# A change to a kernel

A Trainium2 kernel in raw Bass. Each change is traced through the code before it is run; then its result is given, and at the end why.

## The inputs

From the reference program:

~~~python
D_MODEL = 1024
BATCH = 1
SEQ = 256
DEPTH = 2
N_META = 16
N_A_LAYERS = DEPTH // 2
N_B_LAYERS = DEPTH - N_A_LAYERS
N_HEADS = 8
HEAD_DIM = D_MODEL // N_HEADS
N_KV_HEADS = 2
GROUP = N_HEADS // N_KV_HEADS
ROPE_THETA = 500000.0
IDX_HEADS = 4
IDX_DIM = 64
INDEX_TOPK = 256
Q_BLOCK = 128
PEER_HEADS = 8
PEER_QUERY_DIM = 256
PEER_HALF = PEER_QUERY_DIM // 2
N_KEYS = 128
N_EXPERTS = N_KEYS * N_KEYS
PEER_TOPK = 16
PEER_CHUNK = 128
RMS_EPS = 1e-6
A_Q = N_HEADS * HEAD_DIM
A_K = N_KV_HEADS * HEAD_DIM
A_V = N_KV_HEADS * HEAD_DIM
A_QI = IDX_HEADS * IDX_DIM
A_KI = IDX_DIM
A_WI = IDX_HEADS
A_COLS = A_Q + A_K + A_V + A_QI + A_KI + A_WI
A_SPLITS = [A_Q, A_Q + A_K, A_Q + A_K + A_V, A_Q + A_K + A_V + A_QI, A_Q + A_K + A_V + A_QI + A_KI]
kernel_name = "yoco_dsa_stickbreak_peer_meta"
_drawn_inputs = setup_inputs
def setup_inputs(seed: int = 0) -> dict:
    key = jax.random.key(seed)
    ks = jax.random.split(key, 20)
    f32 = jnp.float32
    hd = N_HEADS * HEAD_DIM
    def nrm(k, shape, scale):
        return jax.random.normal(k, shape, f32) * scale
    def gain(k, shape):
        return 1.0 + 0.02 * jax.random.normal(k, shape, f32)
    return {
        "x": nrm(ks[0], (BATCH, SEQ, D_MODEL), 1.0),
        "meta_tokens": nrm(ks[1], (N_META, D_MODEL), 1.0),
        "a_norm": gain(ks[2], (N_A_LAYERS, D_MODEL)),
        "a_w_in": nrm(ks[3], (N_A_LAYERS, D_MODEL, A_COLS), D_MODEL ** -0.5),
        "a_q_norm": gain(ks[4], (N_A_LAYERS, HEAD_DIM)),
        "a_k_norm": gain(ks[5], (N_A_LAYERS, HEAD_DIM)),
        "a_w_o": nrm(ks[6], (N_A_LAYERS, hd, D_MODEL), hd ** -0.5),
        "kv_norm": gain(ks[7], (D_MODEL,)),
        "kv_w": nrm(ks[8], (D_MODEL, 2 * N_KV_HEADS * HEAD_DIM), D_MODEL ** -0.5),
        "b_norm": gain(ks[9], (N_B_LAYERS, D_MODEL)),
        "b_w_q": nrm(ks[10], (N_B_LAYERS, D_MODEL, hd), D_MODEL ** -0.5),
        "b_w_o": nrm(ks[11], (N_B_LAYERS, hd, D_MODEL), hd ** -0.5),
        "ffn_norm": gain(ks[12], (DEPTH, D_MODEL)),
        "peer_w_q": nrm(ks[13], (DEPTH, D_MODEL, PEER_HEADS * PEER_QUERY_DIM), D_MODEL ** -0.5),
        "peer_subkeys": nrm(ks[14], (DEPTH, 2, N_KEYS, PEER_HALF), PEER_HALF ** -0.5),
        "peer_u": nrm(ks[15], (DEPTH, N_EXPERTS, D_MODEL), D_MODEL ** -0.5),
        "peer_v": nrm(ks[16], (DEPTH, N_EXPERTS, D_MODEL), 0.1),
    }
def setup_inputs(seed=0):
    import zlib
    import numpy as np
    out = dict(_drawn_inputs(seed))
    spreads = {}
    factors = {'a_q_norm': 8.0, 'a_k_norm': 8.0, 'kv_norm': 4.544, 'b_norm': 8.0, 'ffn_norm': 5.525}
    for name, (base, spread) in spreads.items():
        noise = np.random.default_rng([zlib.crc32(name.encode()), seed]).standard_normal(out[name].shape)
        drawn = base * np.exp(spread * noise) if base else spread * noise
        out[name] = __import__('jax').numpy.asarray(drawn.astype(out[name].dtype))
    for name, factor in factors.items():
        out[name] = (out[name] * factor).astype(out[name].dtype)
    return out
~~~

## The kernel

This version passes the check below. Parts that the changes do not touch are left out, as marked.

~~~python
from contextlib import ExitStack
import concourse.bass as bass
from concourse import mybir
F32 = mybir.dt.float32
U32 = mybir.dt.uint32
ALU = mybir.AluOpType
ACT = mybir.ActivationFunctionType
AX = mybir.AxisListType
P = 128
D = 1024
KC = D // P
META = 16
# ... lines 13 to 17 left out
HEADS = 8
# ... lines 19 to 40 left out
XC = META + P
class Chain:
    def __init__(self, eng, sem):
        self.eng, self.sem, self.n = eng, sem, 0
# ... lines 45 to 52 left out
def build(nc, x, meta, a_norm, a_w_in, a_q_norm, a_k_norm, a_w_o, kv_norm, kv_w, b_norm, b_w_q, b_w_o,
# ... lines 54 to 56 left out
    with ExitStack() as ctx:
        def sb(name, cols, dt=F32, rows=P):
            return ctx.enter_context(nc.sbuf_tensor(name, [rows, cols], dt))
        def sem(name):
            return ctx.enter_context(nc.semaphore(name))
        bank = ctx.enter_context(nc.psum_tensor("banks", [P, 8, 512], F32))
# ... lines 63 to 68 left out
        hx = hx_t[:, :].rearrange("p (i d) -> p i d", d=D)
        x1_t = sb("x_norm_T", KC * XC)
        xT = x1_t[:, :].rearrange("p (c n) -> p c n", n=XC)
        x2_t = sb("kv_norm_T", KC * XC)
        xT2 = x2_t[:, :].rearrange("p (c n) -> p c n", n=XC)
        qt_t = sb("queries_T", 2 * 4 * XC)
        QT = qt_t[:, :].rearrange("p (s m n) -> p s m n", s=2, n=XC)
        qm_t = sb("meta_queries_T", 2 * P)
        QM = qm_t[:, :].rearrange("p (c m) -> p c m", c=2)
        s_t = sb("scores", 9 * 2 * P)
        S0 = s_t[:, :].rearrange("p (h k) -> p h k", k=2 * P)
        xr_t = sb("x_rows", TILES * D)
        XR = xr_t[:, :].rearrange("p (i d) -> p i d", d=D)
# ... lines 82 to 88 left out
        SC, WK = e_t[:, 0:T], e_t[:, T:2 * T]
        R4 = r_t.rearrange("p (h k) -> p h k", k=T)
        C4 = R4
        q_t = [sb("q_T0", HEADS * META), sb("q_T1", HEADS * P), sb("q_T2", HEADS * P)]
        qT = [a[:, :].rearrange("p (h n) -> p h n", h=HEADS) for a in q_t]
# ... lines 94 to 97 left out
        oT = [a[:, :].rearrange("p (h n) -> p h n", h=HEADS) for a in o_t]
        oT = [oT[0], oT[1], oT[1]]
# ... lines 100 to 104 left out
        XH = sb("x_norm", D)
# ... lines 106 to 131 left out
        XSEL = sb("tokens_of_rows", META)
# ... lines 133 to 161 left out
        U_LATE = [wb_t[:, D * k:D * k + D] for k in range(WB)]
        V_LATE = [hx[:, 0, :], XR[:, 0, :], q_t[1][:, :], q_t[2][:, :], x2_t[:, 0:D], grow[:, :], XH[:, :], o_t[1][:, :]]
        s_x = [sem(f"s_x{i}") for i in range(TILES)]
        s_small = sem("s_small")
# ... lines 166 to 172 stand in the diff
        s_h0s = sem("s_h0s")
        s_h0S = sem("s_h0S")
        s_ev = sem("s_ev")
        s_grow = sem("s_grow")
# ... lines 177 to 188 left out
        s_xh = sem("s_xh")
        s_xhT = sem("s_xhT")
        s_xT = sem("s_xT")
        s_proj = sem("s_proj")
# ... lines 193 to 197 left out
        s_qkT = sem("s_qkT")
        s_qk = sem("s_qk")
# ... lines 200 to 213 left out
        s_pv = sem("s_pv")
        s_oT = sem("s_oT")
        s_wo = sem("s_wo")
        s_res = sem("s_res")
# ... lines 218 to 223 left out
        s_s = sem("s_s")
        s_S = sem("s_S")
# ... lines 226 to 228 left out
        s_dots = sem("s_dots")
# ... lines 230 to 237 left out
        NORM = {("a", 1): 0, ("a", 0): 1, ("a", 2): 2, ("f0", 1): 3, ("f0", 0): 4, ("f0", 2): 5,
                ("b", 0): 6, ("b", 1): 7, ("f1", 1): 8, ("b", 2): 9, ("f1", 2): 10}
        XTC = [2, 4, 6, 8, 10, 12, 14, 18, 20, 24, 26]
        GAIN = {"a": 0, "kv": 1, "b": 2, "f0": 3, "f1": 4}
        PARTS = {p: n + 1 for n, p in enumerate(((1, "x"), (0, "x"), (0, "k"), (1, "k"), (1, "qa"), (1, "qb"),
                                                 (2, "x"), (2, "k"), (2, "q"), (0, "q")))}
        EVICTED = {p: n + 1 for n, p in enumerate(((1, "x"), (0, "x"), (1, "qa"), (1, "qb"), (2, "x"), (2, "q"), (0, "q")))}
        COPIED = {0: 1, 1: 2, 2: 3}
        NORMED = {p: n + 1 for n, p in enumerate(((0, "k"), (1, "k"), (1, "qa"), (1, "qb"), (2, "k"), (2, "q"), (0, "q")))}
        INDEXED = {1: 1, 0: 2, 2: 3}
        TURNED = {p: n + 1 for n, p in enumerate(("x", "k", (1, "qa"), (1, "qb"), (2, "x"), (2, "k"), (2, "q"), (0, "q")))}
        WITH_Q = {(1, "qa"): 1, (1, "qb"): 2, (2, "q"): 3, (0, "q"): 4}
# ... lines 250 to 276 stand in the diff
                _place, _sem, _n, _ = BLOCKS[KEPT_FROM[_b]]
                BLOCKS.append((_place, _sem, _n, None))
                continue
            _until = {v: k for k, v in KEPT_FROM.items()}.get(_b, _b)
            if _b in KEPT_IN:
                _place, _sem = KEPT_IN[_b]
                _before = None
            else:
                _before, _k = slots.pop(slots.index(min(slots)))
                slots.append((_until, _k))
                _place, _sem = wb_t[:, D * _k:D * _k + D], s_wb[_k]
# ... lines 288 to 293 stand in the diff
        def turn_bank(l, i, g, j):
            return 2 - 2 * g + j if (l, i) == (0, 1) else (0, 4, 5)[j]
        def pv_bank(l, i, g):
# ... lines 297 to 309 left out
        def first_block(l, i, kind):
            at = {"wo": 0, "pq": 8} if l == 0 else {"kv": 0, "bq": 4, "wo": 12, "pq": 20}
            return STEPS[l, i] + at[kind]
        GROUPS = ([(0, 1, j) for j in range(8)] + [(0, 0, 0)] + [(0, 2, j) for j in range(8)] +
# ... lines 314 to 317 left out
        for _m in range(1, NG):
# ... lines 319 to 321 left out
        def place_of(r, slot0, first, late, landed):
# ... lines 323 to 325 left out
            turn, j = divmod(r - first, RING + len(late))
# ... lines 327 to 329 left out
            return ring[:, slot, :], s_ld[slot], 16 * (first // RING + turn + 1)
        def row_before(r, first, late):
            return r - RING if r < first else r - RING - len(late) if r >= first + len(late) else -1
        def u_place(r):
            return place_of(r, 0, U_FROM, U_LATE, s_lu)
# ... lines 335 to 341 stand in the diff
        X_ROWS = {(0, 1): 1, (0, 0): 2, (0, 2): 3, (1, 1): 4, (1, 2): 5}
        def half_work(l, i, g, slots):
            return [(k, name, l, i, g) for k, name in zip(slots, ("logits", "soft_a", "soft_b", "turn", "turned", "pv"))] + \
                ([(slots[2] + 1, "soft_c", l, i, g), (slots[2] + 2, "soft_d", l, i, g)] if l else [])
        def norm_work(k, kind, i):
            return [(k, "norm", kind, i), (k + 1, "xhT", kind, i), (k + 2, "xT", kind, i)]
        def blocks_work(name, what, blocks, slots):
            return [(k, name, *what, m) for m, k in zip(blocks, slots, strict=True)]
        def attention_a():
            wo, pq = ("wo", (0, 2)), ("pq", (0, 2))
            return ([(2, "pj", 2, "q"), (9, "pj", 0, "q")] +
                    [(k, "pick", 2, range(r, r + 1)) for k, r in zip((9, 10, 11, 12), range(4, 8))] +
# ... lines 354 to 381 stand in the diff
                work.setdefault(GROUPS[first + slot // 16], []).append((slot % 16, *what))
        def gaps(steps, n, slot):
            for k, name, *what in work.get(GROUPS[n], ()):
# ... lines 385 to 388 left out
        def _(sp):
            sp.dma_start(hx[:, 1, :], x[0, 0:P, :]).then_inc(s_x[1], 16)
            w_rows = a_w_in[0].rearrange("(c p) n -> p c n", p=P)
            def w_in(k, part):
                a, z = PCOLS[part]
                for hf in range(2):
                    c = slice(4 * hf, 4 * hf + 4)
                    w = w_q[:, c, a:z] if a < Q_COLS else w_r[:, c, a - Q_COLS:z - Q_COLS]
                    sp.dma_start(w, w_rows[:, c, a:z]).then_inc(s_win[2 * k + hf], 16)
            for n, g in enumerate((a_norm[0], kv_norm, b_norm[0], ffn_norm[0], ffn_norm[1])):
                sp.dma_start(g_rows[8 * n:8 * n + 8, :], g.rearrange("(c p) -> c p", p=P)).then_inc(s_small, 16)
            w_in(0, "x")
            sp.dma_start(sk_rows, peer_subkeys.rearrange("l c k d -> k (l c) d")).then_inc(s_sk, 16)
            sp.dma_start(hx[:META, 0, :], meta).then_inc(s_x[0], 16)
            for k, part in enumerate(("x", "k", "qa", "qb")):
                if k:
                    w_in(k, part)
                if part == "x":
                    sp.dma_start(RO[:META, 0, :], rope[0:META, :]).then_inc(s_rope, 16)
                    sp.dma_start(RO[:, 1:3, :], rope[META:T, :].rearrange("(i p) c -> p i c", p=P)).then_inc(s_rope, 16)
                    sp.dma_start(qg[:, :], a_q_norm.broadcast_to([P, P])).then_inc(s_rope, 16)
                    sp.dma_start(kg[:, :], a_k_norm.broadcast_to([P, P])).then_inc(s_rope, 16)
                if part == "k":
                    sp.dma_start(hx[:, 2, :], x[0, P:2 * P, :]).then_inc(s_x[2], 16)
            sp.dma_start(grow[:, :], ffn_norm[0:1].broadcast_to([P, D])).then_inc(s_grow, 16)
# ... lines 414 to 439 stand in the diff
            for i in (1, 2):
                sp.wait_ge(s_fin, FIN[1, i])
                sp.dma_start(out[0, (i - 1) * P:i * P, :], hx[:, i, :]).then_inc(s_out, 16)
            sp.wait_ge(s_out, 32)
        @block.gpsimd
        def _(pool):
# ... lines 446 to 461 left out
            pool.affine_select(out=BIAS0[:META, :], in_=BIAS0[:META, :], compare_op=ALU.is_ge,
                               fill=NEG, base=0, pattern=[[-1, META]], channel_multiplier=1).then_inc(s_const, 1)
# ... lines 464 to 466 left out
            pool.sem_inc(s_const, 1)
# ... lines 468 to 471 left out
            def u_rows_of(n, k):
                if k == 0:
                    pool.wait_ge(s_ids, n + 1)
                    if n == 0:
                        pool.wait_ge(s_proj, PARTS[2, "k"])
                r = 16 * n + k
                if r == U_FROM:
                    pool.wait_ge(s_wbu, len(STREAM))
                if row_before(r, U_FROM, U_LATE) >= 0:
                    pool.wait_ge(s_dots, row_before(r, U_FROM, U_LATE) + 1)
                gather(u_rows, IDS[n % 4], k, *u_place(r)[:2])
            def v_rows_of(n, k):
                if n == 0 and k < RING:
                    if k < RING - 1:
                        pool.wait_ge(s_wqu, k + 1)
                    else:
# ... lines 488 to 494 stand in the diff
                    pool.wait_ge(s_vused, row_before(r, V_FROM, V_LATE) + 1)
                gather(v_rows, IDS[n % 4], k, *v_place(r)[:2])
            for s in range(16 * NG + LAG):
# ... lines 498 to 502 left out
        def _(act):
            c = Chain(act, s_actc)
            A = act.activation
            def norm(kind, i):
# ... lines 507 to 515 left out
                else:
                    act.wait_ge(s_res, WO_CHUNK[0 if kind == "f0" else 1, i or 2] + 2)
                A(XH[:n, :], hx[:n, i, :], ACT.Square, accum_out=SSQ[:n, k:k + 1]).then_inc(s_ssq, 1)
# ... lines 519 to 521 left out
                A(XH[:n, :], hx[:n, i, :], ACT.Copy, scale=RS[:n, k:k + 1]).then_inc(s_xh, 1)
            def project(i, part):
                n, b, pj = NT[i], PBANK[i, part], PJ[i, part]
                act.wait_ge(s_proj, PARTS[i, part])
                if part == "q":
                    src, own = bank[:n, b:b + 2, :].rearrange("p b (h d) -> p (b h) d", d=P), hs if i else hs0
# ... lines 528 to 530 left out
                elif part == "k":
                    A(pj[:n, 8:10, :], bank[:n, b, 0:256].rearrange("p (h d) -> p h d", d=P), ACT.Copy)
                    A(V[:n, i, :], bank[:n, b, 256:512], ACT.Copy).then_inc(s_pjd, 1)
# ... lines 534 to 545 left out
            def qk(i, part):
                n, h0, h1 = NT[i], *HEAD_RANGE[part]
                act.wait_ge(s_hms, NORMED[i, part])
                own = hs0 if (i, part) == (0, "q") else hs
                A(own[:n, 20 + h0:20 + h1], own[:n, h0:h1], ACT.Sqrt).then_inc(s_hroot, 1)
            def qk_out(i, part):
                n, (h0, h1) = NT[i], HEAD_RANGE[part]
                act.wait_ge(s_qkT, TURNED[i, part])
                if part in ("qa", "qb"):
                    src = bank[:, 4 if part == "qa" else 5, :].rearrange("p (h n) -> p h n", n=n)
                else:
                    src = bank[:, 0:2, :].rearrange("p b (h n) -> p (b h) n", n=n) if n == P else \
                        bank[:, 0, :8 * n].rearrange("p (h n) -> p h n", n=n)
                A(qT[i][:, h0:h1, :], src, ACT.Copy).then_inc(s_qk, 1)
            def select(i):
                n, keys = NT[i], KEYS[i]
                act.wait_ge(s_idx, i)
                if i == 1:
                    src = bank[:n, 0:2, :].rearrange("p b (t k) -> p t b k", k=256)[:, :, :, :keys]
                    A(R4[:n, :, :keys].rearrange("p (t b) k -> p t b k", b=2), src, ACT.Relu, scale=IDX_SCALE).then_inc(s_relu, 1)
# ... lines 566 to 582 left out
            def turned(l, i, g):
                n, u = NT[i], 2 * ATT[l, i] + g
                act.wait_ge(s_PTp, u + 1)
                A(weights_at(l, i, g)[:n, i, :GROUP * n], bank[:n, turn_bank(l, i, g, i), :GROUP * n], ACT.Copy).then_inc(s_PT, 1)
                if (l, i, g) == (0, 1, 0):
                    A(weights_at(l, i, g)[:META, 0, :GROUP * n], bank[:META, turn_bank(l, i, g, 0), :GROUP * n], ACT.Copy).then_inc(s_PTd, 1)
            def pv(l, i, g):
                n, u = NT[i], 2 * ATT[l, i] + g
                act.wait_ge(s_pv, u + 1)
# ... lines 592 to 612 stand in the diff
                if i == 0:
                    A(S0[:, 8, :], bank[:, 0, 0:2 * P], ACT.Copy).then_inc(s_S, 1)
                    return
                if (l, i) != (0, 1):
                    prev = {(0, 2): 0, (1, 1): 9, (1, 2): 17}[l, i]
                    act.wait_ge(s_ids, prev + 2 * q + 2)
                if (l, i) == (0, 1):
                    act.wait_ge(s_rstd, NORM["f0", 1] + 1)
                    h, root = 1 if q == 0 else 0, RS[:, NORM["f0", 1]:NORM["f0", 1] + 1]
                    A(S0[:, 2 * q + h:2 * q + 2, :], bank[:, q % 2, 2 * P * h:].rearrange("p (h k) -> p h k", k=2 * P), ACT.Copy,
                      scale=root).then_inc(s_S, 1)
                    return
                A(S0[:, 2 * q:2 * q + 2, :], bank[:, q % 2, :].rearrange("p (h k) -> p h k", h=2), ACT.Copy).then_inc(s_S, 1)
            def first_head():
                act.wait_ge(s_wbu, first_block(0, 1, "pq") + 2)
                A(QT[:, 0, 0:2, 0:P], bank[:, 2, 0:2 * P].rearrange("p (m n) -> p m n", n=P), ACT.Copy).then_inc(s_h0, 1)
                act.wait_ge(s_h0s, 1)
                act.wait_ge(s_rstd, NORM["f0", 1] + 1)
                A(S0[:, 0, :], bank[:, 1, 0:2 * P], ACT.Copy, scale=RS[:, NORM["f0", 1]:NORM["f0", 1] + 1]).then_inc(s_h0S, 1)
            def kv(i, m):
                if m < 3:
                    return
                e = EVENTS[1, i, "kv", 0]
                act.wait_ge(s_wbu, first_block(1, i, "kv") + 4)
                a, w = (0, META + P) if i == 1 else (META + P, P)
                A(kT[:, :, a:a + w], bank[:, 2:4, :w], ACT.Copy).then_inc(s_ev, 1)
                if i == 1:
# ... lines 640 to 650 stand in the diff
            A(GE[:, 0:1], ones[:, 0:1], ACT.Sqrt)
            norm("a", 1)
            norm("a", 0)
            project(1, "x")
# ... lines 655 to 678 left out
            def gelu(n, half):
                a = slice(8 * half, 8 * half + 8)
                act.wait_ge(s_dots, 16 * n + 8 * half + 8)
# ... lines 682 to 684 left out
            def x_to_banks(w):
                first, _, (l, i), scores_before = X_BANKS[w]
                act.wait_ge(s_xr, X_ROWS[l, i])
                if scores_before:
                    act.wait_ge(s_S, SCORES[scores_before] + 1)
# ... lines 690 to 692 left out
            def diagonals(n, half):
                act.wait_ge(s_act, 2 * n + half + 1)
                w, own = (P, ident) if GROUPS[n][1] else (META, XSEL)
# ... lines 696 to 727 left out
        def _(dve):
            c = Chain(dve, s_dve)
            tt, ts, stt = dve.tensor_tensor, dve.tensor_scalar, dve.scalar_tensor_tensor
# ... lines 731 to 745 left out
            def xt(kind, i):
# ... lines 747 to 754 left out
                for hf in range(2):
                    dve.wait_ge(s_xhT, 2 * k + hf + 1)
                    src = bank[:, 4 + hf, :4 * n].rearrange("p (c n) -> p c n", n=n)
# ... lines 758 to 794 left out
            def qk(i, part, half=0):
# ... lines 796 to 803 left out
                own = hs0 if (i, part) == (0, "q") else hs
# ... lines 805 to 844 left out
            def select(i, rounds=range(TOPK // 8)):
# ... lines 846 to 852 left out
                for r in rounds:
                    src, dst = (SC, WK) if r % 2 == 0 else (WK, SC)
# ... lines 855 to 867 left out
            def soft_a(l, i, g):
# ... lines 869 to 872 left out
                if l == 0:
                    bias = BIAS[:n, :keys] if i else BIAS0[:n, :]
                    stt(z, logit_banks(l, i, g), SCALE, bias.unsqueeze(1).broadcast_to([n, GROUP, keys]),
                        ALU.mult, ALU.add).then_inc(s_zread, 1)
                    dve.wait_ge(s_zread, u + 1)
                    c.do(dve.reduce_max(red[:n, r:r + 4], z, AX.X))
                    tt(z, z, red[:n, r:r + 4].unsqueeze(2).broadcast_to([n, GROUP, keys]), ALU.subtract).then_inc(s_e1, 1)
# ... lines 880 to 883 left out
            def soft_b(l, i, g):
# ... lines 885 to 888 left out
                if l == 0:
                    c.do(dve.reduce_sum(red[:n, r + 4:r + 8], z, AX.X))
                    c.do(dve.reciprocal(red[:n, r + 8:r + 12], red[:n, r + 4:r + 8]))
                    tt(z, z, red[:n, r + 8:r + 12].unsqueeze(2).broadcast_to([n, GROUP, keys]), ALU.mult).then_inc(s_prob, 1)
# ... lines 893 to 897 left out
            def soft_c(l, i, g):
                n, keys = NT[i], KEYS[i]
                c.need()
                for h in range(GROUP):
                    ins = dve.tensor_tensor_scan(C4[:n, h, 0:keys][:, ::-1], ones[:n, :].broadcast_to([n, keys]),
                                                 E4[:n, h, 0:keys][:, ::-1], 0.0, ALU.mult, ALU.add)
                c.mark(ins)
            def soft_d(l, i, g):
                n, keys = NT[i], KEYS[i]
                z, cs = logits_at(l, i, g)[:n, :, :keys], C4[:n, :, :keys]
                mask = later(i, 1).unsqueeze(1).broadcast_to([n, GROUP, keys])
                c.need()
# ... lines 910 to 920 stand in the diff
                   "xrow": xrow}
            for i in (1, 0):
                norm("a", i)
# ... lines 924 to 1058 left out
        def _(pe):
            mm = pe.matmul
# ... lines 1061 to 1065 left out
            def xht(kind, i):
                k, n = NORM[kind, i], NT[i]
                src = XH[:n, :]
                if (kind, i) == ("f0", 1):
                    src = hx[:n, i, :]
                else:
                    pe.wait_ge(s_xh, k + 1)
                for hf in range(2):
# ... lines 1074 to 1077 left out
                    for m in range(4):
                        cc = 4 * hf + m
                        ins = put(bank[:, 4 + hf, m * n:m * n + n], src[:, P * cc:P * cc + P])
                    ins.then_inc(s_xhT, 1)
            def project(i, part, chunks=range(KC)):
                n, b = NT[i], PBANK[i, part]
                src, o = (xT, META) if i == 1 else (xT2, META if i else 0)
# ... lines 1085 to 1099 left out
                for cc in chunks:
                    if cc % 4 == 0 and (i, part) in ((1, "x"), (0, "k"), (1, "qa"), (1, "qb")):
                        pe.wait_ge(s_win[2 * ("x", "k", "qa", "qb").index(part) + cc // 4], 16)
                    cols = [(0, 512), (512, 1024)] if part == "q" else [(1792, 1856)] if (i, part) == (0, "x") else [PCOLS[part]]
# ... lines 1104 to 1120 left out
            def k_t(i):
# ... lines 1122 to 1124 left out
                if i == 2:
                    pe.wait_ge(s_S, 1)
# ... lines 1127 to 1132 left out
            def qk_t(i, part):
                n, pj, (h0, h1) = NT[i], PJ[i, part], HEAD_RANGE[part]
                pe.wait_ge(s_roped, NORMED[i, part])
                if (i, part) == (2, "q"):
                    pe.wait_ge(s_S, 2)
                    pe.wait_ge(s_qkd, KEPT[2, "k"])
                elif part == "q":
                    pe.wait_ge(s_qk, WITH_Q[2, "q"])
                else:
                    pe.wait_ge(s_xT, XTC[NORM["a", 2]])
# ... lines 1143 to 1147 left out
            def select(i):
# ... lines 1149 to 1152 left out
                for h in range(IDX_HEADS):
                    r = slice(64 * (h % 2), 64 * (h % 2) + 64)
                    dst = bank[:n, h % 2, 256 * (h // 2):256 * (h // 2) + keys] if i == 1 else bank[:n, (0, 1, 2, 6)[h], :keys]
                    ins = mm(dst, qiT[i][r, h // 2, :], kiT[r, :keys], start=True, stop=True)
                ins.then_inc(s_idx, 1)
            def logits(l, i, g):
                n, keys = NT[i], KEYS[i]
                if (l, i) == (0, 1):
                    pe.wait_ge(s_qk, WITH_Q[1, "qb" if g else "qa"])
                    if g == 0:
                        pe.wait_ge(s_pjd, COPIED[1])
                        pe.wait_ge(s_qkd, KEPT["k"])
# ... lines 1165 to 1173 stand in the diff
                    ins = mm(logit_banks(l, i, g)[:, h, :], qT[i][:, GROUP * g + h, :], kT[:, g, :keys], start=True, stop=True)
                ins.then_inc(s_logit, 1)
            def turn(l, i, g):
                n, u = NT[i], 2 * ATT[l, i] + g
# ... lines 1178 to 1186 left out
            def pv(l, i, g):
# ... lines 1188 to 1191 left out
                for j in range(i + 1):
                    kn = NT[j]
                    ins = mm(bank[:, pv_bank(l, i, g), :GROUP * n], V[:kn, j, P * g:P * g + P], weights_at(l, i, g)[:kn, j, :GROUP * n],
                             start=j == 0, stop=j == i)
                ins.then_inc(s_pv, 1)
                if (l, i) != (0, 1):
                    pe.wait_ge(s_oT, u + 1)
            def weights(b, n=512):
                place, landed, value, _ = BLOCKS[b]
                pe.wait_ge(landed, value)
# ... lines 1202 to 1236 stand in the diff
                        for q in range(2):
                            ins = mm(bank[:, to + m // 2, P * q:P * q + P], ws[:, k, P * q:P * q + P], xT[:, cc, o:o + w],
# ... lines 1239 to 1250 stand in the diff
                if se:
# ... lines 1252 to 1258 stand in the diff
                ins.then_inc(s_s, 1)
            def first_scores():
                pe.wait_ge(s_h0, 1)
                for k in range(2):
                    ins = mm(bank[:, 1, P * k:P * k + P], QT[:, 0, k, 0:P], skT[:, k, :], start=True, stop=True)
                ins.then_inc(s_h0s, 1)
            def xrow0():
                pe.wait_ge(s_xh, NORM["f0", 0] + 1)
# ... lines 1267 to 1269 left out
            def kv(i, m):
                b, e = first_block(1, i, "kv") + m, EVENTS[1, i, "kv", 0]
                if m == 0:
                    pe.wait_ge(s_xT, XTC[NORM["b", i]])
                    two_banks(e)
                    two_banks(e + 1)
                o, w = (0, META + P) if i == 1 else (META, P)
                ws = weights(b)
                for k in range(2):
                    cc = 2 * m + k
                    first, last = cc == 0, cc == KC - 1
                    for g in range(KV):
                        mm(bank[:, 2 + g, :w], ws[:, k, P * g:P * g + P], xT2[:, cc, o:o + w], start=first, stop=last)
                    ins = mm(bank[:, 4, 0:256], xT2[:, cc, META:META + P], ws[:, k, 256:512], start=first, stop=last)
                    if i == 1:
# ... lines 1285 to 1298 stand in the diff
            pe.wait_ge(s_setup, 1)
            xht("a", 1)
            project(1, "x")
# ... lines 1302 to 1349 left out
            def v_sum(n, k):
# ... lines 1351 to 1360 left out
                first = k == 0 and (n == 0 or n - 1 in ENDS)
# ... lines 1362 to 1373 left out
def _rope_table():
    import numpy as np
    pos = np.arange(T, dtype=np.float32)
    cols = []
# ... lines 1378 to 1381 left out
    return np.ascontiguousarray(np.concatenate(cols, axis=1).astype(np.float32))
def kernel(**inputs):
# ... lines 1384 to 1389 left out
    for name in _INS + ["rope"]:
        a = _rope_table() if name == "rope" else _np.ascontiguousarray(inputs[name])
        arrays[f"in_{name}_dram"] = a
        args.append(nc.dram_tensor(f"in_{name}_dram", a.shape, _mybir.dt.from_np(a.dtype), kind="ExternalInput").ap())
    args.append(nc.dram_tensor("out_0_dram", (1, 2 * P, D), F32, kind="ExternalOutput").ap())
# ... lines 1395 to 1397 left out
~~~

## The check

Each version is built for the chip and then run in the instruction-level simulator with its race detector on. The run must end, and the outputs must be finite and agree with the reference within bounds. A version can fail by a data race, a semaphore race, a deadlock, NaN or inf, wrong values, a read of memory that it has not written, or a refusal by the build. The simulator fills memory that was never written with NaN and refuses most reads of bytes that still belong to an earlier tile.

## Change 1, to the kernel above

~~~diff
--- before.py
+++ after.py
@@ -166,7 +166,6 @@
         s_rope = sem("s_rope")
         s_win = [sem(f"s_win{c}") for c in range(8)]
         s_wb = [sem(f"s_wb{k}") for k in range(WB)]
-        s_kept = {(l, k): sem(f"s_kept{l}{k}") for l in range(2) for k in range(2 + l)}
         s_wbu = sem("s_wbu")
         s_wqu = sem("s_wqu")
         s_h0 = sem("s_h0")
@@ -250,27 +249,23 @@
         KEPT = {"x": 1, "k": 2, (2, "x"): 3, (2, "k"): 4}
         ATT = {(0, 1): 0, (0, 0): 1, (0, 2): 2, (1, 1): 3, (1, 2): 4}
         STEPS = {(0, 1): 0, (0, 2): 24, (1, 1): 48, (1, 2): 84}
-        WO_FIRST = (0, 1, 4, 5, 2, 3, 6, 7)
-        STREAM = [("a_wo", m) for m in WO_FIRST] + [("pq0", m) for m in range(16)] + \
+        STREAM = [("a_wo", m) for m in range(8)] + [("pq0", m) for m in range(16)] + \
                  [("a_wo", m) for m in range(8)] + [("pq0", m) for m in range(16)] + \
                  ([("kv", m) for m in range(4)] + [("b_wq", m) for m in range(8)] +
                   [("b_wo", m) for m in range(8)] + [("pq1", m) for m in range(16)]) * 2
         EVENTS = {}
         for _l, _i in ((0, 1), (0, 2), (1, 1), (1, 2)):
-            for _k, _m in ((("pq", 4),) if _l == 0 else (("kv", 2), ("bq", 2), ("pq", 4))):
+            for _k, _m in ((("pq", 3 if _i == 1 else 2),) if _l == 0 else (("kv", 2), ("bq", 1), ("pq", 2))):
                 for _q in range(_m):
                     EVENTS[_l, _i, _k, _q] = len(EVENTS)
+        PAIR = []
+        for _l, _i, _k, _q in EVENTS:
+            PAIR.append({(0, 1): (2, 4, 4), (0, 2): (2, 2)}[_l, _i][_q] if _l == 0 else {"kv": (2, 4), "bq": (2,), "pq": (4, 2)}[_k][_q])
         SCORES = {}
         for _l, _i, _n in ((0, 1, 4), (0, 2, 4), (0, 0, 1), (1, 1, 4), (1, 2, 4)):
             for _q in range(_n):
                 SCORES[_l, _i, _q] = len(SCORES)
         KEPT_IN, KEPT_FROM = {}, {}
-        for _l, _kept in ((0, (q_t[1][:, :], x2_t[:, 0:D])), (1, (hx[:, 0, :], XR[:, 0, :], q_t[1][:, :]))):
-            _first, _second = STEPS[_l, 1] + (8 if _l == 0 else 20), STEPS[_l, 2] + (8 if _l == 0 else 20)
-            for _k in range(4):
-                KEPT_FROM[_second + 12 + _k] = _first + 12 + _k
-                if _k < len(_kept):
-                    KEPT_IN[_first + 12 + _k] = _kept[_k], s_kept[_l, _k]
         BLOCKS, loads, slots = [], {}, [(-1, k) for k in range(WB)]
         for _b in range(len(STREAM)):
             if _b in KEPT_FROM:
@@ -288,6 +283,14 @@
             loads[_sem.name] = loads.get(_sem.name, 0) + 1
             BLOCKS.append((_place, _sem, 16 * loads[_sem.name], _before))
         WO_CHUNK = {(0, 1): 0, (0, 2): 2, (1, 1): 4, (1, 2): 6}
+        def quarters(l, i):
+            return [(4 * q, 4, q, q + 1) for q in range(2)] + [(8, 8, 2, 4)] if (l, i) == (0, 1) else [(0, 8, 0, 2), (8, 8, 2, 4)]
+        def pq_part(l, i, m):
+            for e, (first, count, q0, q1) in enumerate(quarters(l, i)):
+                if first <= m < first + count:
+                    return EVENTS[l, i, "pq", e], m - first, count, q0, q1
+        def pq_event(l, i, q):
+            return [EVENTS[l, i, "pq", e] for e, (_, _, q0, q1) in enumerate(quarters(l, i)) if q0 <= q < q1][0]
         PBANK = {(1, "x"): 3, (0, "x"): 7, (0, "k"): 6, (1, "k"): 2, (1, "qa"): 0, (1, "qb"): 1, (2, "x"): 7, (2, "k"): 7,
                  (2, "q"): 6, (0, "q"): 6}
         PCOLS = {"x": (1536, A_COLS), "k": (1024, 1536), "qa": (0, 512), "qb": (512, 1024)}
@@ -335,7 +338,7 @@
         def v_place(r):
             return place_of(r, RING, V_FROM, V_LATE, s_lv)
         ENDS = {7: (0, 1), 8: (0, 0), 16: (0, 2), 24: (1, 1), 32: (1, 2)}
-        X_BANKS = ((110, 127, (0, 1), (0, 0, 0)), (131, 143, (0, 0), None), (147, 189, (0, 2), None),
+        X_BANKS = ((111, 127, (0, 1), (0, 0, 0)), (131, 143, (0, 0), None), (147, 189, (0, 2), None),
                    (263, 271, (0, 2), (1, 1, 3)), (275, 317, (1, 1), None),
                    (391, 399, (1, 1), (1, 2, 3)), (403, 527, (1, 2), None))
         XP = bank[:, 0:2, :].rearrange("p b n -> p (b n)")
@@ -354,28 +357,26 @@
                     blocks_work("pq", (0, 1), range(4, 8), (10, 11, 12, 13)) + [(14, "scores", 0, 1, 1)] +
                     [(15, "qk_a", 2, "q"), (15, "qk", 2, "q"), (17, "qk_b", 2, "q"), (18, "qkT", 2, "q"), (18, "qk_out", 2, "q"),
                      (17, "qk_a", 0, "q"), (17, "qk", 0, "q"), (19, "qk_b", 0, "q"), (20, "qkT", 0, "q"), (20, "qk_out", 0, "q")] +
-                    blocks_work("pq", (0, 1), range(8, 12), (15, 17, 19, 21)) + [(23, "scores", 0, 1, 2)] +
+                    blocks_work("pq", (0, 1), range(8, 12), (15, 17, 19, 21)) +
                     half_work(0, 0, 0, (24, 24, 24, 25, 25, 26)) + half_work(0, 0, 1, (27, 27, 27, 28, 28, 29)) +
-                    blocks_work("pq", (0, 1), range(12, 16), (24, 26, 28, 29)) + [(30, "scores", 0, 1, 3)] +
-                    half_work(0, 2, 0, (31, 31, 33, 35, 37, 38)) + half_work(0, 2, 1, (40, 40, 42, 44, 46, 47)) +
-                    blocks_work(*wo, range(0, 4), (48, 51, 53, 56)) + [(58, "res", 0, 2, 0)] +
-                    blocks_work(*wo, range(4, 8), (59, 61, 64, 67)) + [(69, "res", 0, 2, 1)] +
+                    blocks_work("pq", (0, 1), range(12, 16), (24, 26, 28, 29)) + [(30, "scores", 0, 1, 2), (31, "scores", 0, 1, 3)] +
+                    half_work(0, 2, 0, (32, 32, 34, 36, 37, 38)) + half_work(0, 2, 1, (40, 40, 42, 44, 46, 47)) +
+                    blocks_work(*wo, range(8), (48, 51, 53, 56, 59, 61, 64, 67)) + [(68, "res", 0, 2, 0), (69, "res", 0, 2, 1)] +
                     norm_work(70, "f0", 0) + [(71, "xrow0"), (72, "xrow", 0, 0)] +
                     norm_work(72, "f0", 2) + [(74, "xrow", 0, 2)] +
                     blocks_work(*pq, range(16), (75, 77, 79, 81, 83, 84, 86, 88, 90, 92, 94, 96, 98, 100, 102, 104)) +
-                    [(84, "scores", 0, 2, 0), (91, "scores", 0, 2, 1), (98, "scores", 0, 2, 2), (106, "scores", 0, 2, 3),
-                     (106, "scores", 0, 0, 0)])
+                    [(91, "scores", 0, 2, 0), (92, "scores", 0, 2, 1), (106, "scores", 0, 2, 2), (107, "scores", 0, 2, 3),
+                     (108, "scores", 0, 0, 0)])
         def attention_b(i):
             wo, pq = ("wo", (1, i)), ("pq", (1, i))
             return ((norm_work(18, "b", 0) if i == 1 else []) + norm_work(20 if i == 1 else 19, "b", i) +
                     blocks_work("kv", (i,), range(0, 4), (24, 26, 28, 30)) +
                     blocks_work("bq", (i,), range(0, 8), (32, 33, 35, 37, 39, 41, 43, 45)) +
                     half_work(1, i, 0, (47, 47, 51, 55, 57, 58)) + half_work(1, i, 1, (60, 60, 64, 68, 70, 71)) +
-                    blocks_work(*wo, range(0, 4), (72, 74, 76, 78)) + [(80, "res", 1, i, 0)] +
-                    blocks_work(*wo, range(4, 8), (80, 82, 84, 86)) + [(88, "res", 1, i, 1)] +
+                    blocks_work(*wo, range(8), (72, 74, 76, 78, 80, 82, 84, 86)) + [(87, "res", 1, i, 0), (88, "res", 1, i, 1)] +
                     norm_work(89, "f1", i) + [(91, "xrow", 1, i)] +
                     blocks_work(*pq, range(16), (92, 94, 95, 97, 98, 100, 101, 103, 104, 106, 107, 109, 110, 112, 113, 115)) +
-                    [(99, "scores", 1, i, 0), (105, "scores", 1, i, 1), (111, "scores", 1, i, 2), (117, "scores", 1, i, 3)])
+                    [(104, "scores", 1, i, 0), (105, "scores", 1, i, 1), (116, "scores", 1, i, 2), (117, "scores", 1, i, 3)])
         work = {}
         for first, steps in ((0, attention_a()), (9, attention_b(1)), (17, attention_b(2))):
             for slot, *what in steps:
@@ -414,26 +415,18 @@
             rows = {"a_wo": a_w_o[0], "b_wo": b_w_o[0], "pq0": peer_w_q[0], "pq1": peer_w_q[1], "kv": kv_w,
                     "b_wq": b_w_q[0]}
             rows = {k: w.rearrange("(c p) n -> p c n", p=P) for k, w in rows.items()}
-            def kept_place_free(b):
-                if b < STEPS[1, 1]:
-                    sp.wait_ge(s_pv, 2)
-                    sp.wait_ge(s_proj, PARTS[0, "q"])
-                else:
-                    sp.wait_ge(s_pv, 2 * ATT[1, 1] + 2)
-                    sp.wait_ge(s_xh, NORM["b", 0] + 1)
-                    sp.wait_ge(s_dots, 16 * 9)
             for b, (kind, m) in enumerate(STREAM):
                 if b in KEPT_FROM:
                     continue
                 place, landed, _, before = BLOCKS[b]
-                if b in KEPT_IN:
-                    kept_place_free(b)
-                elif before >= 0:
+                if before >= 0:
                     sp.wait_ge(s_wbu, before + 1)
                 if b == STEPS[1, 1]:
                     sp.wait_ge(s_xr, 3)
                     sp.dma_start(grow[:, :], ffn_norm[1:2].broadcast_to([P, D])).then_inc(s_grow, 16)
-                at, cols, n = 2 * (m % 4), 512 * (m // 4), 512
+                at, cols, n = m % 8, D * (m // 8), D
+                if kind == "kv" or STEPS[0, 1] + 12 <= b < STEPS[0, 1] + 16:
+                    at, cols, n = 2 * (m % 4), 512 * (m // 4), 512
                 if STEPS[0, 1] + 8 <= b < STEPS[0, 1] + 12:
                     at, cols, n = 4 * (m % 2), 256 * (m // 2), 256
                 sp.dma_start(place.rearrange("p (c n) -> p c n", n=n), rows[kind][:, at:at + D // n, cols:cols + n]).then_inc(landed, 16)
@@ -488,7 +481,6 @@
                         pool.wait_ge(s_proj, PARTS[0, "q"])
                 r = 16 * n + k
                 if r == V_FROM:
-                    pool.wait_ge(s_wbu, len(STREAM))
                     pool.wait_ge(s_xr, X_ROWS[1, 2])
                     pool.wait_ge(s_xhT, 2 * len(NORM))
                 if row_before(r, V_FROM, V_LATE) >= 0:
@@ -592,21 +584,32 @@
                 A(oT[i][:, GROUP * g:GROUP * (g + 1), :],
                   bank[:, pv_bank(l, i, g), :GROUP * n].rearrange("p (h n) -> p h n", n=n), ACT.Copy).then_inc(s_oT, 1)
             def pq(l, i, m):
-                if m % 4 < 3:
+                e, at, count, q0, q1 = pq_part(l, i, m)
+                if at < count - 1:
                     return
-                q, e, se = m // 4, EVENTS[l, i, "pq", m // 4], SCORES[l, i, m // 4]
-                w = XC if (l, i) == (0, 2) else P
-                b = 2 + 2 * (e % 2)
+                se = SCORES[l, i, q0]
                 act.wait_ge(s_wbu, first_block(l, i, "pq") + m + 1)
                 if se:
-                    act.wait_ge(s_s, se - 1)
-                if (l, i, q) == (0, 1, 0):
+                    act.wait_ge(s_s, se if count == 8 else se - 1)
+                b = PAIR[e]
+                if (l, i, q0) == (0, 1, 0):
                     A(QT[:, 0, 2:4, 0:P], bank[:, b + 1, 0:2 * P].rearrange("p (m n) -> p m n", n=P), ACT.Copy).then_inc(s_ev, 1)
-                    return
-                src = bank[:, b:b + 2, 0:2 * w].rearrange("p b (m n) -> p b m n", n=w)
-                if w == XC:
-                    A(QM[:, :, :].rearrange("p c (h t) -> p h c t", t=META)[:, 2 * q:2 * q + 2], src[:, :, :, 0:META], ACT.Copy)
-                A(QT[:, q % 2, :, 0:w].rearrange("p (b m) n -> p b m n", b=2), src, ACT.Copy).then_inc(s_ev, 1)
+                elif (l, i) == (0, 2):
+                    own = QT[:, :, :, 0:XC].rearrange("p s m n -> p (s m) n")
+                    meta = QM[:, :, :].rearrange("p c (h t) -> p h c t", t=META)
+                    for j in range(3):
+                        c0, c1 = 3 * j, min(3 * j + 3, 8)
+                        src = bank[:, 2 + j, 0:XC * (c1 - c0)].rearrange("p (m n) -> p m n", n=XC)
+                        for c in range(c0, c1):
+                            A(meta[:, 2 * q0 + c // 2, c % 2, :], src[:, c - c0, 0:META], ACT.Copy)
+                        ins = A(own[:, c0:c1, :], src, ACT.Copy)
+                    ins.then_inc(s_ev, 1)
+                elif count == 8:
+                    A(QT[:, :, :, 0:P].rearrange("p s m n -> p (s m) n"), bank[:, b:b + 2, :].rearrange("p b (m n) -> p (b m) n", n=P),
+                      ACT.Copy).then_inc(s_ev, 1)
+                else:
+                    A(QT[:, q0 % 2, :, 0:P].rearrange("p (b m) n -> p b m n", b=2),
+                      bank[:, b:b + 2, 0:2 * P].rearrange("p b (m n) -> p b m n", n=P), ACT.Copy).then_inc(s_ev, 1)
             def scores(l, i, q):
                 se = SCORES[l, i, q]
                 act.wait_ge(s_s, se + 1)
@@ -640,11 +643,12 @@
                     A(V[:META, 0, :], bank[:META, 5, 0:256], ACT.Copy)
                 A(V[:, i, :], bank[:, 4, 0:256], ACT.Copy).then_inc(s_ev, 1)
             def bq(i, m):
-                if m % 4 < 3:
+                if m < KC - 1:
                     return
-                e = EVENTS[1, i, "bq", m // 4]
+                e = EVENTS[1, i, "bq", 0]
                 act.wait_ge(s_wbu, first_block(1, i, "bq") + m + 1)
-                A(qT[i][:, m - 3:m + 1, :], bank[:, 2 + 2 * (e % 2), :].rearrange("p (h n) -> p h n", n=P), ACT.Copy).then_inc(s_ev, 1)
+                b = PAIR[e]
+                A(qT[i][:, :, :], bank[:, b:b + 2, :].rearrange("p b (h n) -> p (b h) n", n=P), ACT.Copy).then_inc(s_ev, 1)
             gap = {"norm": norm, "qk": qk, "qk_out": qk_out, "soft_a": soft, "soft_d": soft_d, "turned": turned,
                    "pv": pv, "pq": pq, "scores": scores, "kv": kv, "bq": bq, "pj": project}
             act.wait_ge(s_ones, 1)
@@ -910,11 +914,13 @@
                 c.do(tt(z, z, cs, ALU.subtract))
                 tt(z, z, mask, ALU.min).then_inc(s_e3, 1)
             def res(l, i, m):
-                q = WO_CHUNK[l, i] + m
-                dve.wait_ge(s_wo, q + 1)
+                if m == 0:
+                    dve.wait_ge(s_wo, WO_CHUNK[l, i] // 2 + 1)
+                else:
+                    dve.wait_ge(s_wbu, first_block(l, i, "wo") + HEADS)
                 d = slice(512 * m, 512 * m + 512)
                 if (l, i) == (0, 2):
-                    tt(hx[:META, 0, d], hx[:META, 0, d], bank[:META, 4, :], ALU.add)
+                    tt(hx[:META, 0, d], hx[:META, 0, d], bank[:META, 4 - 2 * m, :], ALU.add)
                 tt(hx[:, i, d], hx[:, i, d], bank[:, 3 + 2 * m, :], ALU.add).then_inc(s_res, 1)
             gap = {"norm": norm, "xT": xt, "qk_a": qk_a, "qk_b": qk_b, "pick": select, "soft_a": soft_a, "soft_b": soft_b, "soft_c": soft_c, "soft_d": soft_d,
                    "turned": turned, "res": res,
@@ -1165,9 +1171,9 @@
                     else:
                         pe.wait_ge(s_pj, EVICTED[1, "qb"])
                 elif l == 0 and g == 0:
-                    pe.wait_ge(s_S, 4 if i else 3)
+                    pe.wait_ge(s_S, 4 if i else 2)
                 if l == 1 and g == 0:
-                    pe.wait_ge(s_ev, EVENTS[1, i, "bq", 1] + 1)
+                    pe.wait_ge(s_ev, EVENTS[1, i, "bq", 0] + 1)
                     pe.wait_ge(s_S, SCORES[(0, 0, 0) if i == 1 else (1, 1, 3)] + 1)
                     pe.wait_ge(s_dots, X_BANKS[2 if i == 1 else 4][1] + 1)
                 for h in range(GROUP):
@@ -1202,35 +1208,35 @@
                 return place.rearrange("p (c n) -> p c n", n=n)
             def two_banks(e):
                 if e >= 2:
-                    pe.wait_ge(s_ev, e - 1)
-                return 2 + 2 * (e % 2)
+                    pe.wait_ge(s_ev, e if PAIR[e] == PAIR[e - 1] else e - 1)
+                return PAIR[e]
             def wo(l, i, m):
                 b = first_block(l, i, "wo") + m
-                if (l, i) == (0, 1):
-                    if m % 4 == 0:
-                        pe.wait_ge(s_oT, m // 4 + 1)
-                    m = WO_FIRST[m]
-                hf = m // 4
-                if (l, i) == (0, 2) and m == 4:
-                    pe.wait_ge(s_res, WO_CHUNK[l, i] + 1)
-                w = weights(b)
-                for k in range(2):
-                    h = 2 * (m % 4) + k
-                    ins = mm(bank[:, 3 + 2 * hf, :], oT[i][:, h, :], w[:, k, :], start=h == 0, stop=h == HEADS - 1)
+                if (l, i) == (0, 1) and m % 4 == 0:
+                    pe.wait_ge(s_oT, m // 4 + 1)
+                w = weights(b, D)
+                for hf in range(2):
+                    d = slice(512 * hf, 512 * hf + 512)
+                    ins = mm(bank[:, 3 + 2 * hf, :], oT[i][:, m, :], w[:, 0, d], start=m == 0, stop=m == HEADS - 1)
                     if (l, i) == (0, 2):
-                        ins = mm(bank[:META, 4, :], oT[0][:, h, :], w[:, k, :], start=h == 0, stop=h == HEADS - 1)
+                        ins = mm(bank[:META, 4 - 2 * hf, :], oT[0][:, m, :], w[:, 0, d], start=m == 0, stop=m == HEADS - 1)
+                    if m == HEADS - 1 and hf == 0:
+                        ins.then_inc(s_wo, 1)
                 ins.then_inc(s_wbu, 1)
-                if m % 4 == 3:
-                    pe.wait_ge(s_wbu, b + 1)
-                    pe.sem_inc(s_wo, 1)
             def pq(l, i, m):
                 o, w = (0, META + P) if (l, i) == (0, 2) else (META, P)
-                b, e = first_block(l, i, "pq") + m, EVENTS[l, i, "pq", m // 4]
+                b, (e, at, count, q0, q1) = first_block(l, i, "pq") + m, pq_part(l, i, m)
                 if m == 0:
                     pe.wait_ge(s_xT, XTC[NORM[("f0", "f1")[l], i]])
                     pe.wait_ge(s_relu, 2)
-                to = two_banks(e) if m % 4 == 0 else 2 + 2 * (e % 2)
-                ws = weights(b, 256 if (l, i) == (0, 1) and m < 4 else 512)
+                if (l, i) == (0, 2):
+                    to, by = PAIR[e], 3
+                    if at == 0:
+                        two_banks(e)
+                else:
+                    to, by = two_banks(e) if at == 0 else PAIR[e], count // 2
+                n = D if count == 8 else 256 if m < 4 else 512
+                ws = weights(b, n)
                 if (l, i) == (0, 1) and m < 4:
                     for k in range(4):
                         cc = 4 * (m % 2) + k
@@ -1239,12 +1245,12 @@
                                      start=cc == 0 and q == 0, stop=cc == KC - 1, skip_group_check=True)
                     ins.then_inc(s_wbu, 1)
                     return
-                for k in range(2):
-                    cc = 2 * (m % 4) + k
-                    for q in range(4):
-                        a = w * (q % 2)
-                        ins = mm(bank[:, to + q // 2, a:a + w], ws[:, k, P * q:P * q + P], xT[:, cc, o:o + w],
-                                 start=cc == 0 and q % 2 == 0, stop=cc == KC - 1, skip_group_check=True)
+                for k in range(D // n):
+                    cc = D // n * at + k
+                    for q in range(n // P):
+                        a = w * (q % by)
+                        ins = mm(bank[:, to + q // by, a:a + w], ws[:, k, P * q:P * q + P], xT[:, cc, o:o + w],
+                                 start=cc == 0 and q % by == 0, stop=cc == KC - 1, skip_group_check=True)
                 ins.then_inc(s_wbu, 1)
             def scores(l, i, q):
                 se = SCORES[l, i, q]
@@ -1252,7 +1258,7 @@
                     pe.wait_ge(s_S, se)
                 if se == 2:
                     pe.wait_ge(s_qk, WITH_Q[0, "q"])
-                pe.wait_ge(s_ev, EVENTS[l, i or 2, "pq", q if i else 3] + 1)
+                pe.wait_ge(s_ev, pq_event(l, i or 2, q if i else 3) + 1)
                 for k in range(2 if se == 0 else 0, 4 if i else 2):
                     qs = QM[:, k, :] if i == 0 else QT[:, q % 2, k, :][:, META:XC] if (l, i) == (0, 2) else QT[:, q % 2, k, 0:P]
                     ins = mm(bank[:, q % 2, P * k:P * k + P], qs, skT[:, 2 * l + k % 2, :], start=True, stop=True)
@@ -1285,14 +1291,13 @@
                         ins = mm(bank[:META, 5, 0:256], xT2[:, cc, 0:META], ws[:, k, 256:512], start=first, stop=last)
                 ins.then_inc(s_wbu, 1)
             def bq(i, m):
-                b, e = first_block(1, i, "bq") + m, EVENTS[1, i, "bq", m // 4]
-                to = two_banks(e) if m % 4 == 0 else 2 + 2 * (e % 2)
-                ws = weights(b)
-                for k in range(2):
-                    cc = 2 * (m % 4) + k
-                    for h in range(4):
-                        ins = mm(bank[:, to, P * h:P * h + P], ws[:, k, P * h:P * h + P], xT[:, cc, META:META + P],
-                                 start=cc == 0 and h == 0, stop=cc == KC - 1, skip_group_check=True)
+                b, e = first_block(1, i, "bq") + m, EVENTS[1, i, "bq", 0]
+                to = two_banks(e) if m == 0 else PAIR[e]
+                ws = weights(b, D)
+                for h in range(HEADS):
+                    a = P * (h % 4)
+                    ins = mm(bank[:, to + h // 4, a:a + P], ws[:, 0, P * h:P * h + P], xT[:, m, META:META + P],
+                             start=m == 0 and h % 4 == 0, stop=m == KC - 1, skip_group_check=True)
                 ins.then_inc(s_wbu, 1)
             gap = {"xhT": xht, "qkT": qk_t, "logits": logits, "turn": turn, "pv": pv, "wo": wo,
                    "pq": pq, "scores": scores, "xrow0": xrow0, "kv": kv, "bq": bq}
~~~

### Trace

1. The diff, in order.
- `s_kept` is removed. `STREAM` loses `WO_FIRST`. `EVENTS` becomes 3 and 2 pq events for layer 0, and kv 2, bq 1, pq 2 for layer 1. `PAIR` is new, and `KEPT_*` are left empty.
- `quarters`, `pq_part` and `pq_event` are new.
- `X_BANKS` starts at 111. The slots of scores, half_work and res move.
- SP: `kept_place_free` is removed and the block shapes change.
- Pool: the `s_wbu` wait at `V_FROM` is removed.
- ACT: `pq` and `bq` evict larger groups.
- DVE: `res` has new waits, and a new meta bank 2.
- PE: the logits waits `s_S` and `s_ev` change; `two_banks`, `wo`, `pq`, `scores` and `bq` change.

2. Do the block shapes agree between SP and PE? For (0,1) pq m=0..3, SP loads n=256 and PE uses 256. For (0,1) m=4..7 (b=12..15), SP uses `2 * (m % 4)`, column 512, n=512; PE has n=512, cc=2*at+k. For m=8..15, row m%8, columns 1024 to 2047, n=1024; PE has cc=at and 8 chunks. kv keeps 512. a_wo row m meets `oT[i][:, m, :]`. They agree.

3. Do the bank numbers stay inside banks and pairs? `PAIR` by event: 2,4,4 | 2,2 | 2,4,2,4,2 | 2,4,2,4,2. For (0,2), by=3 and w=144, so 432 columns lie in each of banks 2 and 3, and 288 in bank 4. The start flag falls on the first chunk of each bank (q%3==0) at cc 0, as the PSUM page asks when groups share a bank. ACT reads c0=0,3,6 with QM index `2 * q0 + c // 2`: heads 0..3, then 4..7. Correct.

4. Does `two_banks` cover reuse? e=2 waits `s_ev` 2, e=4 waits 4, e=5 waits 5, e=6 waits 5, e=7 waits 6, e=8 waits 7, e=9 waits 8, e=10 waits 10. e=3 waits only 2 although it also writes bank 4, which event 2 used. PE has already executed scores (0,1,2) at slot 30, whose `pq_event` wait is `s_ev` 3. That closes e=3.

5. Does `res` read finished banks? `s_wo` rises once per wo, on the last matmul of hf=0 (for (0,2) the meta one in bank 4). The waits are 1,2,3,4. Matmuls complete in program order per the Trainium skill's tensor-engine page, so bank 3 is done too. m=1 waits `s_wbu` first_block+8, the last matmul. Banks 3 and 4 are read while PE writes 5 and 2: different banks.

6. Is QT overwritten early? ACT for (0,1) m=15 has se=2, count 8, and waits `s_s` 2, so scores 0 and 1 have read both halves. (0,2): 4, then 6; (1,1): 9, then 11. All cover both halves.

7. The removed Pool wait: `V_LATE` includes `q_t[1]`, which formerly held kept weights. None are kept now. `X_ROWS[1, 2]` follows res of (1,2), which follows wo, hence the reads of q and o. No use of the removed blocks remains in the printed lines.

8. `X_BANKS` 111: scores (0,0,0) sits at 108, three rows ahead. Layer 1 has scores (1,1,3) at row 144+117=261 with first 263, two ahead. A margin of three is not tighter.

9. Now the moved scores (0,1,2). Before, it stood at slot 23, ahead of the (0,0) logits at 24. Now it stands at 30. Which waits travelled with it? Its PE code holds `if se == 2:` `pe.wait_ge(s_qk, WITH_Q[0, "q"])`, a wait for s_qk 4. That wait moves from slot 23 to slot 30.

10. Who needs it earlier? `logits(0, 0, 0)` at slot 24 reads `qT[i][:, GROUP * g + h, :]` with i=0. `qT[0]` is written by ACT's `qk_out(0, "q")` at slot 20: `A(qT[i][:, h0:h1, :], src, ACT.Copy).then_inc(s_qk, 1)`, the fourth count. For l=0, i=0, g=0 the body of logits takes `elif l == 0 and g == 0`, now `s_S` 2. The count 2 comes from scores (0,1,1) at slot 14, before qk_out. Formerly it was 3, and the third score's matmuls came after the s_qk 4 wait on PE.

11. Does another PE wait between 20 and 24 supply it? `qk_t(0, "q")` at 20 waits `s_roped` 7 and `s_qk` WITH_Q[2,"q"]=3, one short. pq m=11 at 21 waits for its weights, whose DMA waits on `s_wbu`, a PE count. The m=12 block at slot 24 stands after logits in the work list and waits likewise. `two_banks(2)` ran at slot 15. None reaches 4.

12. Could the interleaved `v_sum` close it transitively? That needs ACT work issued after qk_out that PE awaits before slot 24. gelu and diagonals come by halves of eight rows; the half after rows 8..15 needs dots up to row 23. `v_sum` and LAG are left out, so an accidental order remains possible but no printed line shows one.

13. What would happen unordered? PE issues qkT(0,q), which fills bank 0, and ACT starts its copy only after `s_qkT`. PE meanwhile goes on through pq 11 to logits with `s_S` 2 already met. logits reads `qT[0]` while ACT may still write it. If its banks include bank 0 (`logit_banks` is left out), ACT's read of bank 0 also meets a PE write, which the PSUM page makes a collision. The SBUF pair alone is an access pair without an order.

14. Other operands: `QT[:, :, :, 0:P]` merges s and m with strides 4*144 and 144, legal. The bank sources are fp32 read by ACT, legal. Event 2 in banks 4 and 5 over slots 15 to 30 meets qkT(2,q) and qkT(0,q), whose readers use banks 0 and 1. Old quarter 3 held banks 4 and 5 beside the (0,0) half work too.

15. Weighing: every other place closes on a printed wait. The moved s_qk wait leaves the read of `qT[0]` in the (0,0) logits with no printed order after ACT's write. The forecast is a data race on `qT[0]`, reported by the detector; only an order hidden in the left-out `v_sum` lines could cover it.

Verdict before the run: it fails with a data race (chance of passing: 33 in 100).

### Result

The version failed with a data race.

~~~text
RaceCondition: Single-core race (core 0)
READ(q_T0) without proper synchronization with prior op WRITE(q_T0) which is Activation instruction #96, but this READ is only synchronized with Activation instructions through #91.
Prior Instruction I-4766 : ACT Activation wait:S[s_qkT]>=8 out=[dt.float32@q_T0_set:[[128, 128], [1, 128]]] in=[dt.float32@banks_set:[[4096, 128], [1, 128]], 0, 1, 0] func=ActivationFunctionType.Copy  update:S[s_qk]++1
Current Instruction I-10573 :  PE Matmult wait:S[s_S]>=2 out=[dt.float32@banks_set:[[4096, 16], [1, 16]]] in=[dt.float32@keys_T_set:[[544, 128], [1, 16]], dt.float32@q_T0_set:[[128, 128], [1, 16]]] start_tensor_calc=True stop_tensor_calc=True tile_size=(128, 32) tile_position=(0, 0) 
~~~

## Trying a fix

Steps 10 and 15 found this: `q_T0` in the message is `qT[0]`, Activation #96 is the copy after `s_qkT` 8, and PE's `s_S` 2 reaches only #91. The `(0, 0)` logits need their own wait for `s_qk` 4.

~~~diff
--- before.py
+++ after.py
@@ -1173,4 +1173,6 @@
                 elif l == 0 and g == 0:
                     pe.wait_ge(s_S, 4 if i else 2)
+                    if not i:
+                        pe.wait_ge(s_qk, WITH_Q[0, "q"])
                 if l == 1 and g == 0:
                     pe.wait_ge(s_ev, EVENTS[1, i, "bq", 0] + 1)
~~~

The fourth `s_qk` count is the copy into `q_T0`, so it now precedes the `(0, 0)` logits and also ends ACT's read of bank 0. No cycle is seen: `qkT` and `qk_out` stand at slot 20, the logits at 24, and PE formerly waited for the same count at slot 23. The later scores slots and left-out bank users could still hide a second fault; the printed bank and QT waits close. Chance of passing: 77 in 100.

The patched version passed the check.

The run confirms that the new wait ends the reported race and that nothing else in this version fails the check; the patched version was not run on a chip. The patch cures the fault and keeps the later `scores` slots and the `s_S` count of 2. It gives up nothing that was sound, because logits that start before the copy ends are the race itself. The wait under `if se == 2:` is now redundant, and no other printed place needs mending. The try credits #91 to `s_S` 2, but PE has also waited for `s_qk` 3 in `qk_t(0, "q")`, and that count comes from `qk_out(2, "q")`, which runs on ACT after the second `s_S` count. So #91 is the furthest that all of PE's waits together reach, and `s_S` 2 alone reaches less far.

## Why change 1 failed

A wait for a count covers only the accesses that are ordered before that count. The lowered `s_S` count is met at slot 14, before `qk_out(0, "q")` has run. In the passing kernel the reader was protected twice: its neighbour `scores(0, 1, 2)` held the needed wait on PE at slot 23, and the old `s_S` count of 3 came from ACT's part of that step, which follows the copy of slot 20 in ACT's queue.

A chip could be harmed too: the Trainium skill's overview says the engines run in parallel and synchronize only through semaphores, so the matmul can read unfinished queries.

The trace in hindsight. The forecast before the first run held, by the true cause. Steps 9 to 11 decided it, and they hold. Recounted: `WITH_Q[2, "q"]` is 3, `NORMED` for (0, "q") is 7, and the `PAIR` and `two_banks` waits come out as stated.

Step 12 left open an order hidden in `v_sum`; the race report settles that none existed. Step 13 rested on the left-out `logit_banks` for a collision in bank 0: the message names only the SBUF pair, so the collision remains not shown. The new wait also follows ACT's read of bank 0, so the patched version does not have it in either case.

To carry over. When a schedule change moves a step later, list every wait inside it and check whether a step that now runs before it relied on that wait for its own operands. When a change lowers a semaphore count, check that each access which the old count covered and the new one does not is still ordered in another way where the waiting engine depends on it.
